# A change to a kernel

A Trainium2 kernel in raw Bass. Each change is traced through the code before it is run; then its result is given, and at the end why.

## The inputs

From the reference program:

~~~python
D_MODEL = 1024
BATCH = 1
SEQ = 1024
DEPTH = 2
CTX_LEN = 256
GRID_W = 64
ROPE_BASE = 10000.0
Q_BLOCK = 128
RMS_EPS = 1e-6
LN_EPS = 1e-5
A_WIDTH = 512
A_KERNEL = 31
B_HEADS = 4
B_HEAD_DIM = 64
B_V_DIM = 2 * B_HEAD_DIM
B_QK_COLS = B_HEADS * 2 * B_HEAD_DIM
B_WIDTH = B_HEADS * B_V_DIM
AB_IN = 2 * A_WIDTH + 2 * B_QK_COLS + B_WIDTH
AB_OUT = A_WIDTH + B_WIDTH
C_HEADS = 16
C_NOPE = 64
C_ROPE = 32
C_V = 64
C_Q_RANK = 768
C_KV_RANK = 256
C_IN = C_Q_RANK + C_KV_RANK + C_ROPE
FFN_HIDDEN = 2816
FFN_KERNEL = 3
N_EVEN = (DEPTH + 1) // 2
N_ODD = DEPTH // 2
kernel_name = 'hybrid_conv_diffattn_mla_dit_trunk'
_drawn_inputs = setup_inputs
def setup_inputs(seed: int = 0) -> dict:
    key = jax.random.key(seed)
    ks = iter(jax.random.split(key, 40))
    def nrm(shape, scale):
        return jax.random.normal(next(ks), shape, jnp.float32) * scale
    def gain(shape):
        return 1.0 + nrm(shape, 0.05)
    D = D_MODEL
    F = FFN_HIDDEN
    return {
        'x': nrm((BATCH, SEQ, D), 1.0),
        'c': nrm((BATCH, D), 1.0),
        'ctx': nrm((BATCH, CTX_LEN, D), 1.0),
        'c_ctx': nrm((D,), 1.0),
        'ada_w': nrm((DEPTH, D, 6 * D), 0.5 * D ** -0.5),
        'ada_b': nrm((DEPTH, 6 * D), 0.02),
        'norm_mix_pre': gain((DEPTH, D)),
        'norm_mix_post': gain((DEPTH, D)),
        'norm_ffn_pre': gain((DEPTH, D)),
        'norm_ffn_post': gain((DEPTH, D)),
        'ffn_w_up': nrm((DEPTH, D, 2 * F), D ** -0.5),
        'ffn_conv_w': nrm((DEPTH, FFN_KERNEL, F), FFN_KERNEL ** -0.5),
        'ffn_conv_b': nrm((DEPTH, F), 0.02),
        'ffn_w_down': nrm((DEPTH, F, D), F ** -0.5),
        'ab_w_in': nrm((N_EVEN, D, AB_IN), D ** -0.5),
        'a_conv_w': nrm((N_EVEN, A_KERNEL, A_WIDTH), A_KERNEL ** -0.5),
        'a_conv_b': nrm((N_EVEN, A_WIDTH), 0.02),
        'a_ln_g': gain((N_EVEN, A_WIDTH)),
        'a_ln_b': nrm((N_EVEN, A_WIDTH), 0.02),
        'b_lambda': nrm((N_EVEN, 4, B_HEAD_DIM), 0.1),
        'b_subln': gain((N_EVEN, B_V_DIM)),
        'ab_w_out': nrm((N_EVEN, AB_OUT, D), AB_OUT ** -0.5),
        'c_w_in': nrm((N_ODD, D, C_IN), D ** -0.5),
        'c_q_norm': gain((N_ODD, C_Q_RANK)),
        'c_kv_norm': gain((N_ODD, C_KV_RANK)),
        'c_w_uq': nrm((N_ODD, C_Q_RANK, C_HEADS * (C_NOPE + C_ROPE)), C_Q_RANK ** -0.5),
        'c_w_ukv': nrm((N_ODD, C_KV_RANK, C_HEADS * (C_NOPE + C_V)), C_KV_RANK ** -0.5),
        'c_w_out': nrm((N_ODD, C_HEADS * C_V, D), (C_HEADS * C_V) ** -0.5),
    }
def setup_inputs(seed=0):
    import zlib
    import numpy as np
    out = dict(_drawn_inputs(seed))
    spreads = {}
    factors = {'norm_mix_pre': 3.671,
     'norm_ffn_post': 2.856,
     'ffn_conv_b': 7.992,
     'a_conv_b': 7.653,
     'a_ln_g': 5.226,
     'a_ln_b': 8.0,
     'b_lambda': 7.274,
     'b_subln': 3.791,
     'c_q_norm': 8.0,
     'c_kv_norm': 3.805}
    for name, (base, spread) in spreads.items():
        noise = np.random.default_rng([zlib.crc32(name.encode()), seed]).standard_normal(out[name].shape)
        drawn = base * np.exp(spread * noise) if base else spread * noise
        out[name] = jnp.asarray(drawn.astype(out[name].dtype))
    for name, factor in factors.items():
        out[name] = (out[name] * factor).astype(out[name].dtype)
    return out
~~~

## The kernel

This version passes the check below. Parts that the changes do not touch are left out, as marked.

~~~python
import math
from collections import namedtuple
from contextlib import ExitStack, contextmanager
import numpy as np
import concourse.bass as bass
from concourse import mybir
F32 = mybir.dt.float32
F32R = mybir.dt.float32r
ALU = mybir.AluOpType
ACT = mybir.ActivationFunctionType
AX = mybir.AxisListType
P = 128
# ... lines 13 to 16 left out
SEQ = 1024
CTX = 256
T = SEQ + CTX
XT = SEQ // P
TT = T // P
# ... lines 22 to 27 left out
B_HEADS = 4
B_DIM = 64
LAMBDA_INIT = 0.8 - 0.6 * math.exp(-0.3 * 0)
C_HEADS = 16
C_NOPE = 64
# ... lines 33 to 38 left out
FT = FFN // P
# ... lines 40 to 43 left out
    def __init__(self, sem, ahead=0, step=1):
        self.sem, self.ahead, self.step = sem, ahead, step
# ... lines 46 to 48 left out
def stage(nc, name, signals, ahead=(), inherited=()):
    ahead = dict(ahead)
    handles = [nc.alloc_semaphore(name=f"{name}_{n}") for n in signals]
# ... lines 52 to 54 left out
    nc.clear_and_free_semaphores(handles + list(inherited))
# ... lines 56 to 75 left out
        self.first, self.groups, self.width, self.ks, self.ring = first, groups, width, ks, ring
# ... lines 77 to 94 left out
        src = self.ada_w[layer].rearrange("(k p) n -> p k n", p=P)
# ... lines 96 to 136 left out
class TokenTail:
# ... lines 138 to 188 left out
    def store_x(self, sp, turn, dst):
        s = self.s
        sp.wait_ge(s.x_new.sem, turn + 1)
        sp.dma_start(dst, self.x[:, turn % 3, :]).then_inc(self.x_stored[turn % 3].sem, 16)
# ... lines 193 to 291 left out
class FirstHead:
    LOADS = 6
    def __init__(self, nc, ctx):
        self.q, self.k_hi, self.k_lo = (ctx.enter_context(nc.sbuf_tensor(f"da_first_{n}", [P, 2, T], F32R))
                                        for n in ("q", "k_hi", "k_lo"))
# ... lines 297 to 302 stand in the diff
def load_heads(sp, qk, h, q, k_hi, k_lo, signal):
    rows = B_HEADS * 2 * B_DIM
# ... lines 305 to 311 left out
class FirstInputs:
    def __init__(self, nc, ctx, head):
        self.raw = ctx.enter_context(nc.sbuf_tensor("ab_raw", [P, 2, KD, P], F32))
        self.w_hi, self.w_lo = head.pieces(head.k_hi), head.pieces(head.k_lo)
# ... lines 316 to 333 left out
def first_norm(nc, inputs, silu, consts, squares, c, c_ctx, ada_w, ada_b, gain, x, ctx_rows, w_in):
# ... lines 335 to 338 left out
    with ExitStack() as ctx:
# ... lines 340 to 346 left out
        x_t = sb("x", [P, TT, D])
# ... lines 348 to 353 left out
        turned = ctx.enter_context(nc.psum_tensor("norm_turned", [P, 2, 2, BANK], F32))
# ... lines 355 to 484 left out
def project_conv_diff(nc, inputs, head, lam_vecs, h_hi, h_lo, conv_out, qk, v_rows, w_in, conv_w, conv_b, cos, sin, turn):
# ... lines 486 to 496 left out
    with ExitStack() as ctx:
# ... lines 498 to 515 left out
        qk_stored, v_stored = [s.qk0_stored, s.qk1_stored], [s.v0_stored, s.v1_stored]
# ... lines 517 to 527 left out
        def _(sp):
# ... lines 529 to 549 left out
            sp.dma_start(rows[:, 0:SEQ], src[:, 0:SEQ]).then_inc(head.conv_stored, 16)
            sp.dma_start(rows[:, SEQ:T], src[:, SEQ + HALO:T + HALO]).then_inc(head.conv_stored, 16)
        @block.scalar
        def _(act):
# ... lines 554 to 561 left out
            def hi(piece, dst):
                if piece >= 2:
                    act.wait_ge(raw_in[piece % 2].sem, 16 * (piece // 2))
                act.activation(dst, raw[:, piece % 2, :, :], ACT.Copy).then_inc(s.hi_done.sem, 1)
# ... lines 566 to 585 left out
            def first_step(i):
# ... lines 587 to 589 left out
                if i >= 2:
                    act.wait_ge(s.conv_stored.sem, 32 * (i - 1))
# ... lines 592 to 631 left out
            def values(t):
# ... lines 633 to 635 left out
                if t >= 2:
                    act.wait_ge(v_stored[t % 2].sem, 16 * (t // 2))
# ... lines 638 to 753 left out
        def _(pool):
            def store_conv(i):
                pool.wait_ge(s.conv_done.sem, i + 1)
                rows, src = conv_out[i * P:(i + 1) * P, :], conv[:, i % 2, :]
                pool.dma_start(rows[:, 0:SEQ], src[:, 0:SEQ]).then_inc(s.conv_stored.sem, 16)
                pool.dma_start(rows[:, SEQ:T], src[:, SEQ + HALO:T + HALO]).then_inc(s.conv_stored.sem, 16)
# ... lines 760 to 763 left out
                pool.wait_ge(s.qk_lo_done.sem, n + 1)
                pool.dma_start(qk[1][n * P:(n + 1) * P, :], qk_t[:, j, :]).then_inc(qk_stored[j].sem, 16)
# ... lines 766 to 772 stand in the diff
                if i >= 2:
                    store_conv(i - 2)
# ... lines 775 to 778 left out
            for t in range(2, TT):
                if t == 4:
                    store_conv(AT - 2)
                store_v(t)
# ... lines 783 to 789 stand in the diff
                i, part = divmod(piece, 4)
                j = piece % 2
# ... lines 792 to 803 left out
            def turned(i, j):
                n = i * 2 + j
                pe.wait_ge(s.copied.sem, n + 1)
                if n:
                    pe.wait_ge(s.sin_part.sem, n)
                for c in range(2):
                    mm = pe.matmul(turn_ps[:, c, :], turn[:, :], qk_t[:, j, c * BANK:(c + 1) * BANK],
                                   start=True, stop=True)
                mm.then_inc(s.turned.sem, 1)
# ... lines 813 to 849 left out
def bare_stage(nc, name, signals):
    handles = {n: nc.alloc_semaphore(name=f"{name}_{n}") for n in signals}
# ... lines 852 to 875 left out
class FirstLatents:
# ... lines 877 to 880 left out
    def __init__(self, nc, ctx, y_sum, gates, post, pre, x_old, x_new):
# ... lines 882 to 891 left out
        self.handles = [nc.alloc_semaphore(name=f"lat_{n}") for n in self.SIGNALS]
# ... lines 893 to 964 left out
class FirstWeights:
# ... lines 966 to 970 left out
        src = self.w_up.rearrange("(k p) (two f) -> p k two f", p=P, two=2)[:, :, self.GATE, 0:P]
        sp.dma_start(raw.rearrange("p (k n) -> p k n", n=P), src).then_inc(signal, 16)
    def split(self, dve, raw, loaded, rounded, done):
        dve.wait_ge(loaded, 16)
# ... lines 975 to 1156 left out
        self.groups, self.tiles = groups, sum(groups)
# ... lines 1158 to 1269 left out
def ffn_halved(nc, name, tokens, begun, plain, order, operands, prepared, lines, temps, sums, s_rows, acts, y_sum, banks,
# ... lines 1271 to 1273 left out
    N = 2 * PAIRS
    PL, PV = plain, plain // 2
    LAST = 7 * (N - PL)
# ... lines 1277 to 1298 left out
    items = [(g, f) for g in range(len(groups)) for f in range(FT)]
    def begins(g):
        return sum(groups[:g])
    with ExitStack() as ctx:
# ... lines 1303 to 1436 left out
        def _(act):
# ... lines 1438 to 1522 left out
            def split_down(j):
# ... lines 1524 to 1526 left out
                for i in range(2):
                    r = LAST + 2 + 2 * j + i
                    if j < 2:
                        act.wait_ge(s.step, r - 3 if r - 4 != LAST else r - 4)
# ... lines 1531 to 1551 left out
        def _(dve):
# ... lines 1553 to 1564 left out
            def join(n, f, t, a, b, done):
# ... lines 1566 to 1573 left out
                for i, (at_acc, m, col) in enumerate(pieces(t)):
                    dst = gate[f][:, col:col + m] if n % 2 == 0 else temps[f][:, at_acc:at_acc + m]
# ... lines 1576 to 1810 left out
        self.turned, self.product = [], []
# ... lines 1812 to 1822 left out
def diff_attention(nc, head, joined, o_heads, qk, v_rows, ident, silu, mod, ada_w, ada_b, ada_first):
    KT = T // P
    UNITS = [(u, 0) for u in range(XT)] + [(u, XT) for u in range(XT, TT)]
    NU = len(UNITS)
    ALL = B_HEADS * NU
# ... lines 1828 to 1833 left out
    def groups(n):
        first = unit(n)[1]
        return [list(range(a, min(a + 4, KT))) for a in range(first, KT, 4)]
# ... lines 1837 to 1841 left out
    def pair_at(n):
        p = (n - QP - 1) // QP
        return p if n % QP == 1 and 0 <= p < ALL // QP else None
    turn_fills, product_fill, ada_fill, released = [], [], [], []
    for n in range(ALL + QP):
        if n < ALL:
# ... lines 1848 to 1857 left out
    copies_before = [sum(map(len, turn_fills[:n + 1])) for n in range(ALL)]
    with ExitStack() as ctx:
        def sb(label, shape, dt=F32):
            return ctx.enter_context(nc.sbuf_tensor(f"da_{label}", shape, dt))
        q_st = [head.q, sb("q_stacked", [P, 2, T], F32R)]
        k_hi = [head.k_hi, sb("k_hi", [P, 2, T], F32R)]
        k_lo = [head.k_lo, sb("k_lo", [P, 2, T], F32R)]
# ... lines 1865 to 1869 left out
        lam_t = head.lam
# ... lines 1871 to 1874 left out
        t_ps = ctx.enter_context(nc.psum_tensor("da_turned", [P, 2, BANK], F32))
        s = ctx.enter_context(stage(nc, "da", [
# ... lines 1877 to 1883 stand in the diff
                       lambda g: t_ps[:, ada_fill[g] % 2, 0:D // 4], joined.mod_rows)
        block = ctx.enter_context(nc.Block())
        NEG_MAX, SUMS, INVERSE, FACTOR = 0, 2, 4, 6
        @block.sync
        def _(sp):
# ... lines 1889 to 1893 left out
            def values(h):
                if h >= 2:
                    sp.wait_ge(s.o_full.sem, (h - 1) * PAIRS)
# ... lines 1897 to 1902 stand in the diff
            m.load(sp, 1)
# ... lines 1904 to 1926 left out
        def _(act):
# ... lines 1928 to 1951 left out
            for n in range(ALL):
                if n + 1 < ALL:
# ... lines 1954 to 1956 left out
        def _(dve):
# ... lines 1958 to 1974 left out
            def combine(n):
                first, st = unit(n)[1] * P, stats[:, n % 4, :]
                a, b = e1[:, n % 3, first:T], e2[:, n % 2, first:T]
                dve.wait_ge(s.exp1.sem, n + 1)
                dve.wait_ge(s.exp2.sem, n + 1)
                dve.reciprocal(st[:, INVERSE:INVERSE + 2], st[:, SUMS:SUMS + 2]).then_inc(s.inverse.sem, 1)
                dve.wait_ge(s.inverse.sem, n + 1)
                dve.scalar_tensor_tensor(out=st[:, FACTOR:FACTOR + 1], in0=st[:, INVERSE + 1:INVERSE + 2],
                                         scalar=lam_small[:, 5:6], in1=st[:, SUMS:SUMS + 1], op0=ALU.mult,
                                         op1=ALU.mult).then_inc(s.factor.sem, 1)
                dve.wait_ge(s.factor.sem, n + 1)
                dve.scalar_tensor_tensor(out=a, in0=b, scalar=st[:, FACTOR:FACTOR + 1], in1=a, op0=ALU.mult,
                                         op1=ALU.add).then_inc(s.p_done.sem, 1)
            def output(pair):
# ... lines 1989 to 1991 left out
                dve.tensor_tensor(o_t[:, pair % 2, :], t_ps[:, product_fill[pair] % 2, 0:QP * P], pt[:, pair % 2, KT, :], ALU.mult)\
# ... lines 1993 to 2002 stand in the diff
                    m.add(dve, window(n - 1))
# ... lines 2004 to 2016 left out
        def _(pe):
            def scores(n, half):
# ... lines 2019 to 2021 left out
                if n == 0 and half == 0:
                    pe.wait_ge(head.loaded, 16 * head.LOADS)
                elif n % NU == 0 and half == 0:
                    pe.wait_ge(qk_in[j].sem, 16 * head.LOADS * (n // NU // 2 + j))
# ... lines 2026 to 2039 left out
            def turned(n, at):
                f, group = turn_fills[n][at], groups(n)[at]
                if at == 0:
                    pe.wait_ge(s.p_done.sem, n + 1)
                free(f)
                for g, kt in enumerate(group):
                    mm = pe.transpose(t_ps[:, f % 2, g * P:(g + 1) * P], e1[:, n % 3, kt * P:(kt + 1) * P],
                                      ident[:, :])
                if group[-1] == KT - 1:
                    g = len(group)
                    mm = pe.transpose(t_ps[:, f % 2, g * P:(g + 1) * P],
                                      stats[:, n % 4, INVERSE:INVERSE + 1].broadcast_to([P, P]), ident[:, :])
                mm.then_inc(s.t_full.sem, 1)
# ... lines 2053 to 2063 left out
                scores(0, half)
            for half in range(2):
# ... lines 2066 to 2075 stand in the diff
                    free(ada_fill[window(n)])
                    m.product(pe, window(n))
class JoinInputs:
    SIGNALS = ["uo0_in", "uo1_in", "small_in", "cols_in", "gates_in", "w0_in", "w1_in", "w2_in", "w3_in", "w4_in", "w5_in",
               "w6_in", "w7_in", "tail_stored", "last_row_stored"]
    def __init__(self, nc, ctx, conv_out, o_heads, ln_g, ln_b, subln, w_out, gate_rows, scale_rows, shift_rows, pre_gain,
# ... lines 2082 to 2095 left out
        self.handles = [nc.alloc_semaphore(name=f"out0_{n}") for n in self.SIGNALS]
# ... lines 2097 to 2100 left out
    def store_tails(self, sp):
        pairs, s = TT // QP, self.signals
        for at in (pairs - 2, pairs - 1):
# ... lines 2104 to 2110 left out
        for src, a in ((self.conv_out, 0), (self.o_heads, AT)):
# ... lines 2112 to 2142 left out
def join_project(nc, joined, y_hi, y_lo, post_gain, x_old, x_new, ident, first, more_hi, more_lo, even_ps, sums_ps, first_acc,
                 first_tokens):
    AT = A_WIDTH // P
    N = TT
# ... lines 2147 to 2153 left out
    with ExitStack() as ctx:
# ... lines 2155 to 2177 left out
        uo_in, w_in, loaded = joined.uo_in, joined.w_in, joined.signals
# ... lines 2179 to 2186 left out
        def _(sp):
# ... lines 2188 to 2206 left out
            sp.wait_ge(loaded.tail_stored.sem, 32)
# ... lines 2208 to 2210 left out
            for t in range(1, N + 1):
                inputs(t + 2)
                if t == N - 1:
                    sp.wait_ge(x_stored[(N - 3) % 3].sem, 16 * ((N - 3) // 3 + 1))
                    sp.wait_ge(s.h_done.sem, N - 2)
                    first.load(sp, first_raw, s.first_in.sem)
# ... lines 2217 to 2220 left out
            sp.wait_ge(loaded.last_row_stored.sem, 32)
# ... lines 2222 to 2317 left out
        def _(act):
# ... lines 2319 to 2378 left out
            act.wait_ge(loaded.small_in.sem, 48)
# ... lines 2380 to 2403 left out
        def _(dve):
# ... lines 2405 to 2439 left out
            def prepare():
                dve.wait_ge(loaded.cols_in.sem, 80)
# ... lines 2442 to 2446 left out
                dve.wait_ge(loaded.gates_in.sem, 32)
# ... lines 2448 to 2485 left out
            dve.wait_ge(loaded.small_in.sem, 48)
# ... lines 2487 to 2503 left out
            for t in range(N + 3):
                normalise(t + 1)
                centre(t + LEAD)
                if t == N:
                    dve.wait_ge(s.y_full.sem, N)
                    first.split(dve, first_raw, s.first_in.sem, s.first_hi.sem, s.first_lo.sem)
# ... lines 2510 to 2547 left out
def project_out(nc, name, y_hi, y_lo, tokens, weights, post, pre, x_old, x_new, ident, begun, late, third):
    N = tokens // P
# ... lines 2550 to 2552 left out
    with ExitStack() as ctx:
# ... lines 2554 to 2558 left out
        turned = ctx.enter_context(nc.psum_tensor(f"{name}_turned", [P, 2, BANK], F32))
        h_rows = ctx.enter_context(nc.sbuf_tensor(f"{name}_h_rows", [P, 2, KD, P], F32))
        tail = TokenTail(nc, ctx, name, s, post, pre, 2 if tokens > SEQ else 1, N, ident, None, turned, True)
        first_in = [s.first0_in, s.first1_in, s.first2_in]
# ... lines 2563 to 2573 left out
        def _(sp):
# ... lines 2575 to 2578 left out
            for t in range(N):
                if t == N - 1:
                    sp.wait_ge(s.w_used.sem, 1)
                    for h in range(begun.loads):
                        begun.load_up(sp, h, first_in[h].sem)
# ... lines 2584 to 2639 left out
        def _(act):
# ... lines 2641 to 2657 left out
            def first_split(b):
                f, kh = divmod(b, 2)
                act.wait_ge(first_in[kh].sem, 16)
# ... lines 2661 to 2768 left out
    N = TT
# ... lines 2770 to 2783 left out
    def groups(t):
        return ((0, 0, 4), (1, 4, LT), (2, LT, LT + 1)) if t < XT else ((1, QT, LT), (2, LT, LT + 1))
# ... lines 2786 to 2805 left out
        turned = ctx.enter_context(nc.psum_tensor("lat_turned", [P, 2, BANK], F32))
# ... lines 2807 to 3040 left out
def load_head(sp, h, q, k, q_parts, k_parts, signal):
    for dst, src in ((k[0], k_parts[0]), (q[0], q_parts[0]), (q[1], q_parts[1]), (k[1], k_parts[1])):
        sp.dma_start(dst[0:C_NOPE, :].bitcast(F32), src[h * C_NOPE:(h + 1) * C_NOPE, :]).then_inc(signal, 16)
    first = C_HEADS * C_NOPE + h * C_ROPE
    for dst, src in zip(q, q_parts):
        sp.dma_start(dst[C_NOPE:C_NOPE + C_ROPE, :].bitcast(F32), src[first:first + C_ROPE, :]).then_inc(signal, 16)
def load_positions(sp, k, k_parts, signal):
    for dst, src in zip(k, k_parts):
# ... lines 3049 to 3055 stand in the diff
    k_chunks, q_chunks = token_chunks(T), token_chunks(SEQ)
    GROUP = 4
    GROUPS = C_HEADS // GROUP
    KV_W, Q_W = GROUP * 2 * C_V, GROUP * HD
    KP = len(k_chunks)
    KH, QT = C_HEADS // 2, 3 * GROUPS
    WSLOTS = 3
    items = [("k", 0), ("kpe", 0)] + [("k", j) for j in range(1, KH)] + [("v", t) for t in range(TT)]
# ... lines 3064 to 3070 stand in the diff
    def rests_before(n):
        return sum(has_rest[m] for m in range(n % 2, n, 2))
    at_pe = [n for n, (kind, _) in enumerate(items) if kind == "pe"]
    with ExitStack() as ctx:
# ... lines 3075 to 3078 left out
        wkv_hi, wkv_lo = (sb(f"wkv_{n}", [P, KK, 2, C_HEADS * C_V], F32R) for n in ("hi", "lo"))
# ... lines 3080 to 3090 left out
        s = ctx.enter_context(stage(nc, "up", [
            "x0_in", "x1_in", "w0_in", "w1_in", "tables_in", "pe_in", "x_hi", "x_split", "w_hi", "w_split", "full",
            "pe_step", "pe_sum", "q_copied", "q_turned", "q_step", "q_sum", "tile_hi", "tile_split",
            "hi_done", "lo_done", "hi0_stored", "hi1_stored", "lo0_stored", "lo1_stored"], inherited=(first_w_in,)))
# ... lines 3095 to 3108 left out
        def q_raw(m):
            g, r = divmod(m, 3)
            heads = w_raw[:, g % 2, :].rearrange("p (k h c) -> p k h c", k=CK, c=HD)
            if r == 0:
                return heads[:, :, :, C_NOPE:HD]
            return heads[:, :, 2 * (r - 1):2 * r, 0:C_NOPE]
        def q_half(w, m):
            return w[:, m % WSLOTS, :, :].rearrange("p k (h c) -> p k h c", c=C_ROPE if m % 3 == 0 else C_NOPE)
# ... lines 3117 to 3119 left out
        def _(sp):
# ... lines 3121 to 3151 left out
            for item in (("k", 0), ("kpe", 0), ("pe", 0), ("nope", 0)):
                n = items.index(item)
                sp.wait_ge(hi_stored[n % 2].sem, 16 * (n // 2 + 1))
                sp.wait_ge(lo_stored[n % 2].sem, 16 * (rests_before(n) + 1))
# ... lines 3156 to 3165 stand in the diff
                pe.wait_ge(s.q_copied.sem, g + 1)
                if g:
                    pe.wait_ge(s.q_step.sem, 2 * g)
                for a, n in q_chunks:
                    mm = pe.matmul(turn_ps[:, a:a + n], turn[:, :], q_t[:, g % 2, a:a + n], start=True, stop=True)
                mm.then_inc(s.q_turned.sem, 1)
            def bank_read(n):
                kind, j = items[n]
                if kind == "kpe":
                    pe.wait_ge(s.pe_step.sem, 1)
                elif kind == "v":
                    pe.wait_ge(s.hi_done.sem, n + 1)
                elif kind == "pe":
                    pe.wait_ge(s.q_copied.sem, j + 1)
                else:
                    pe.wait_ge(s.lo_done.sem, rests(n))
            for n, (kind, j) in enumerate(items):
# ... lines 3183 to 3194 left out
                elif kind == "kpe":
# ... lines 3196 to 3199 left out
                elif kind == "v":
                    pe.wait_ge(s.w_split.sem, GROUPS)
                    rows = slice(j * P, (j + 1) * P)
                    for a, width in token_chunks(C_HEADS * C_V):
# ... lines 3204 to 3220 left out
        def _(act):
# ... lines 3222 to 3233 left out
            def q_weights(m):
                g = m // 3
# ... lines 3236 to 3242 stand in the diff
            def rounded(n, src, width, rows=P, scale=1.0):
# ... lines 3244 to 3250 left out
            for n, (kind, j) in enumerate(items):
# ... lines 3252 to 3261 left out
                elif kind == "v":
                    room(n)
                    act.activation(out_hi[:, n % 2, 0:C_HEADS * C_V].bitcast(F32), src[:, 0:C_HEADS * C_V], ACT.Copy)\
# ... lines 3265 to 3267 left out
                    elif j < CK + WSLOTS:
                        q_weights(j - CK)
                else:
                    m = tile_of(kind, j)
                    if kind == "pe":
                        if j >= 2:
                            act.wait_ge(s.lo_done.sem, rests(at_pe[j - 2]))
# ... lines 3275 to 3284 left out
        def _(dve):
# ... lines 3286 to 3295 left out
            def q_weights(m):
# ... lines 3297 to 3299 left out
                if m % 3 == 2:
# ... lines 3301 to 3307 stand in the diff
            kv_weights(0)
# ... lines 3309 to 3311 left out
            for n, (kind, j) in enumerate(items):
# ... lines 3313 to 3315 left out
                if kind == "k":
                    room(n)
                    dve.tensor_tensor(out[:, 0:T], src[:, 0:T], hi[:, 0:T], ALU.subtract)\
                       .then_inc(s.lo_done.sem, 1)
                    if j < 2:
                        kv_weights(2 + j)
                elif kind == "kpe":
# ... lines 3323 to 3333 left out
                    dve.tensor_tensor(out[0:C_ROPE, 0:T], pe_t[:, :], hi[0:C_ROPE, 0:T], ALU.subtract)\
                       .then_inc(s.lo_done.sem, 1)
                elif kind == "v":
                    if j < CK:
                        latents(KP + j)
                    elif j < CK + WSLOTS:
                        q_weights(j - CK)
                else:
                    m = tile_of(kind, j)
                    if m % 3 == 1:
# ... lines 3344 to 3352 left out
                        dve.tensor_tensor(out_lo[:, (n - 1) % 2, 0:SEQ], turned,
                                          out_hi[:, (n - 1) % 2, 0:SEQ].bitcast(F32), ALU.subtract)\
                           .then_inc(s.lo_done.sem, 1)
                    if kind == "nope":
                        room(n)
                        dve.scalar_tensor_tensor(out=out[:, 0:SEQ], in0=src[:, 0:SEQ], scalar=SCALE,
                                                 in1=hi[:, 0:SEQ], op0=ALU.mult, op1=ALU.subtract)\
                           .then_inc(s.lo_done.sem, 1)
# ... lines 3361 to 3363 left out
        def _(pool):
            for n, (kind, j) in enumerate(items[:N - LAST]):
                hi, lo = (x[:, n % 2, :].bitcast(F32) for x in (out_hi, out_lo))
                pool.wait_ge(s.hi_done.sem, n + 1)
                if kind == "v":
                    pool.dma_start(v_rows[j * P:(j + 1) * P, :], hi[:, 0:C_HEADS * C_V])\
                        .then_inc(hi_stored[n % 2].sem, 16)
                    continue
                if kind in ("k", "kpe"):
                    dst, width = k_parts, T
                    first, rows = (j * P, P) if kind == "k" else (C_HEADS * C_NOPE, C_ROPE)
                else:
                    dst, width, rows = q_parts, SEQ, P
                    first = j * P if kind == "nope" else C_HEADS * C_NOPE + j * P
                pool.dma_start(dst[0][first:first + rows, :], hi[0:rows, 0:width]).then_inc(hi_stored[n % 2].sem, 16)
                pool.wait_ge(s.lo_done.sem, rests(n))
                pool.dma_start(dst[1][first:first + rows, :], lo[0:rows, 0:width]).then_inc(lo_stored[n % 2].sem, 16)
            for m in range(2):
# ... lines 3382 to 3388 stand in the diff
    PAIRS = UNITS // 2
    PER_HEAD = XT // 2
    chunks = token_chunks(T)
    groups = (range(0, 4), range(4, 8), range(8, KT))
# ... lines 3393 to 3407 left out
    with ExitStack() as ctx:
        def sb(label, shape, dt=F32):
            return ctx.enter_context(nc.sbuf_tensor(f"mla_{label}", shape, dt))
        qs = q_first, [sb(f"q_{n}", [HD, SEQ], F32R) for n in ("hi", "lo")]
        ks = k_first, [sb(f"k_{n}", [HD, T], F32R) for n in ("hi", "lo")]
# ... lines 3413 to 3420 left out
        inv = sb("inv", [P, UNITS])
        s_ps = ctx.enter_context(nc.psum_tensor("mla_scores", [P, 2, 3 * BANK], F32))
# ... lines 3423 to 3429 stand in the diff
        @block.sync
        def _(sp):
            def head(h):
# ... lines 3433 to 3435 left out
            def values(h):
                if h >= 2:
                    sp.wait_ge(s.o_done.sem, (h - 1) * PER_HEAD)
# ... lines 3439 to 3444 stand in the diff
            head(1)
            values(1)
            for h in range(2, C_HEADS):
                head(h)
# ... lines 3449 to 3454 left out
        def _(pe):
            def scores(n, c):
# ... lines 3457 to 3459 left out
                if c == 0:
                    if n == 0:
                        pe.wait_ge(first_in, 16 * FIRST_LOADS)
                    elif t == 0:
# ... lines 3464 to 3475 left out
            def bank_free(f):
# ... lines 3477 to 3481 left out
                if at == PRODUCT:
                    pe.wait_ge(s.o_done.sem, pair)
# ... lines 3484 to 3486 left out
                if (unit, group) in by_vector:
                    pe.wait_ge(s.copied_vector.sem, vector)
                else:
                    pe.wait_ge(s.copied_scalar.sem, scalar)
            def turned(n, g):
                f = fill(n, g)
                if g == 0:
                    pe.wait_ge(s.exp.sem, n + 1)
                bank_free(f)
                for m, kt in enumerate(groups[g]):
                    mm = pe.transpose(t_ps[:, f % 2, m * P:(m + 1) * P], e[:, n % E_SLOTS, kt * P:(kt + 1) * P],
                                      ident[:, :])
                if n % 2 and g == 2:
                    pe.wait_ge(s.inv_spread.sem, n // 2 + 1)
                    mm = pe.transpose(t_ps[:, f % 2, 2 * P:3 * P], inv_rows[:, n // 2 % 2, :], ident[:, :])
                mm.then_inc(s.t_full.sem, 1)
            def product(pair):
# ... lines 3504 to 3507 left out
                pe.wait_ge(s.copied_vector.sem, vector)
                pe.wait_ge(s.copied_scalar.sem, scalar)
# ... lines 3510 to 3540 left out
        def _(act):
# ... lines 3542 to 3549 left out
            def turn_copy(n, g):
# ... lines 3551 to 3558 left out
                ins.then_inc(s.copied_scalar.sem, 1)
# ... lines 3560 to 3569 left out
        def _(dve):
# ... lines 3571 to 3576 left out
            def turn_copy(n, g):
# ... lines 3578 to 3581 left out
                dve.tensor_copy(pt[:, n // 2 % 2, n % 2, group[0]:group[-1] + 1, :],
                                t_ps[:, f % 2, 0:len(group) * P].rearrange("p (k n) -> p k n", n=P))\
                   .then_inc(s.copied_vector.sem, 1)
# ... lines 3585 to 3587 left out
            def output(p):
                f = product_fill(p)
                dve.wait_ge(s.t_full.sem, fills(f))
                if p >= 2:
                    dve.wait_ge(s.y_done.sem, p - 1)
# ... lines 3593 to 3597 left out
                ins.then_inc(s.o_done.sem, 1)
# ... lines 3599 to 3611 left out
        def _(pool):
# ... lines 3613 to 3620 left out
            for p in range(PAIRS):
                if p + 1 < PAIRS:
                    if p:
                        pool.wait_ge(s.y_done.sem, p)
# ... lines 3625 to 3630 left out
                pool.wait_ge(s.o_done.sem, p + 1)
                pool.tensor_copy(hi, src).then_inc(s.y_rounded.sem, 1)
                pool.wait_ge(s.y_rounded.sem, p + 1)
                pool.tensor_tensor(lo, src, hi.bitcast(F32), ALU.subtract).then_inc(s.y_done.sem, 1)
# ... lines 3635 to 3638 left out
def trunk(nc, i, consts, ropes, out):
# ... lines 3640 to 3646 left out
        first = (layer * 6 + part) * D
# ... lines 3648 to 3650 left out
    with ExitStack() as ctx:
        def sb(label, shape, dt=F32):
            return ctx.enter_context(nc.sbuf_tensor(label, shape, dt))
        ident, turn_a, turn_c = (sb(n, [P, P]) for n in ("ident", "turn_a", "turn_c"))
        silu = sb("silu", [P, KD, BLOCK])
        heads = ExitStack()
        head = FirstHead(nc, heads)
# ... lines 3658 to 3677 left out
        with ExitStack() as layer0:
# ... lines 3679 to 3695 left out
            first_w_in = nc.alloc_semaphore(name="first_w_in")
# ... lines 3697 to 3743 left out
        q_parts = [scratch(f"mla_q_{part}", C_HEADS * (C_NOPE + C_ROPE), SEQ) for part in ("hi", "lo")]
        k_parts = [scratch(f"mla_k_{part}", C_HEADS * C_NOPE + C_ROPE, T) for part in ("hi", "lo")]
        mla_v = scratch("mla_v", T, C_HEADS * C_V)
        with ExitStack() as layer1:
            first_head = ExitStack()
# ... lines 3749 to 3763 stand in the diff
            with nc.sbuf_tensor("upper1_hi", [P, 2, D], F32R) as upper_hi, nc.sbuf_tensor("upper1_lo", [P, 2, D], F32R) as upper_lo:
# ... lines 3765 to 3838 left out
~~~

## The check

Each version is built for the chip and then run in the instruction-level simulator with its race detector on. The run must end, and the outputs must be finite and agree with the reference within bounds. A version can fail by a data race, a semaphore race, a deadlock, NaN or inf, wrong values, a read of memory that it has not written, or a refusal by the build. The simulator fills memory that was never written with NaN and refuses most reads of bytes that still belong to an earlier tile.

## Change 1, to the kernel above

~~~diff
--- before.py
+++ after.py
@@ -297,6 +297,7 @@
         self.lam = ctx.enter_context(nc.sbuf_tensor("da_lam", [P, 4, B_DIM], F32))
         self.loaded = nc.alloc_semaphore(name="first_head_in")
         self.conv_stored = nc.alloc_semaphore(name="last_conv_stored")
+        self.v_stored = nc.alloc_semaphore(name="last_v_stored")
     def pieces(self, tensor):
         return tensor[:, :, :].rearrange("p a t -> p (a t)")[:, 0:2 * KD * P]\
             .rearrange("p (j k n) -> p j k n", j=2, n=P)
@@ -766,7 +767,7 @@
             def store_v(t):
                 pool.wait_ge(s.v_copied.sem, t + 1)
                 pool.dma_start(v_rows[t * P:(t + 1) * P, :], v_t[:, (t % 2) * BANK:(t % 2 + 1) * BANK])\
-                    .then_inc(v_stored[t % 2].sem, 16)
+                    .then_inc(head.v_stored if t == TT - 1 else v_stored[t % 2].sem, 16)
             for i in range(AT):
                 if i:
                     store_qk(i - 1, 1)
@@ -783,7 +784,7 @@
             pool.wait_ge(s.conv_stored.sem, 32 * (AT - 1))
             for j in range(2):
                 pool.wait_ge(qk_stored[j].sem, 32 * AT)
-                pool.wait_ge(v_stored[j].sem, 16 * TT // 2)
+                pool.wait_ge(v_stored[j].sem, 16 * len(range(j, TT - 1, 2)))
         @block.tensor
         def _(pe):
             def product(piece, between=None):
@@ -1877,7 +1878,7 @@
             "qk0_in", "qk1_in", "v0_in", "v1_in", "lam_step", "lam_exp", "lam_done",
             "s1_full", "s2_full", "max1", "max2", "exp1", "exp2", "inverse", "factor", "p_done",
             "t_full", "t_copied", "o_full", "o_out", "o0_stored", "o1_stored"] + Modulation.SIGNALS,
-            inherited=(head.loaded, head.conv_stored)))
+            inherited=(head.loaded, head.conv_stored, head.v_stored)))
         qk_in, v_in = [s.qk0_in, s.qk1_in], [s.v0_in, s.v1_in]
         o_stored = [s.o0_stored, s.o1_stored]
         m = Modulation(nc, ctx, "da", s, silu, mod, ada_w, ada_b, ada_first, ADA_GROUPS, D // 4, KD, 1,
@@ -1897,6 +1898,7 @@
                 sp.dma_start(v[:, h % 2, :, :], v_rows.rearrange("(t p) n -> p t n", p=P)[:, :, h * P:(h + 1) * P])\
                   .then_inc(v_in[h % 2].sem, 16)
             sp.wait_ge(head.conv_stored, 32)
+            sp.wait_ge(head.v_stored, 16)
             values(0)
             m.load(sp, 0)
             next_head(1)
@@ -1993,10 +1995,10 @@
                    .then_inc(s.o_out.sem, 1)
             maxima(0)
             for n in range(ALL + QP + 1):
+                if n < ALL:
+                    combine(n)
                 if n + 1 < ALL:
                     maxima(n + 1)
-                if n < ALL:
-                    combine(n)
                 if n and pair_at(n - 1) is not None:
                     output(pair_at(n - 1))
                 if n and window(n - 1) is not None:
@@ -2066,10 +2068,10 @@
                 scores(1, half)
             for n in range(ALL + QP):
                 for at in range(3):
+                    if n < ALL and at < len(groups(n)):
+                        turned(n, at)
                     if n + 2 < ALL and at < 2:
                         scores(n + 2, at)
-                    if n < ALL and at < len(groups(n)):
-                        turned(n, at)
                 if pair_at(n) is not None:
                     product(pair_at(n))
                 if window(n) is not None:
@@ -3049,7 +3051,7 @@
         sp.dma_start(dst[C_NOPE:C_NOPE + C_ROPE, :].bitcast(F32),
                      src[C_HEADS * C_NOPE:C_HEADS * C_NOPE + C_ROPE, :]).then_inc(signal, 16)
 def project_heads(nc, q_parts, k_parts, v_rows, cq, ckv_t, k_pe, k_tail, w_first, first_w_in, w_uq, w_ukv, cos, sin, turn, q_first, k_first, first_in,
-                  last_stored):
+                  last_stored, rope_stored):
     CK, KK = C_Q_RANK // P, C_KV_RANK // P
     HD = C_NOPE + C_ROPE
     SCALE = HD ** -0.5
@@ -3064,7 +3066,7 @@
     for g in range(GROUPS):
         items += [("pe", g), ("nope", 2 * g), ("nope", 2 * g + 1)]
     N = len(items)
-    LAST = 2
+    LAST = 3
     has_rest = [kind != "v" for kind, _ in items]
     def rests(n):
         return sum(has_rest[:n + 1])
@@ -3156,10 +3158,11 @@
             load_positions(sp, k_first, k_parts, first_in)
             load_head(sp, 0, q_first, k_first, q_parts, k_parts, first_in)
             for n in range(N - LAST, N):
-                first = items[n][1] * P
+                first = items[n][1] * P + (C_HEADS * C_NOPE if items[n][0] == "pe" else 0)
                 for dst, src, done, value in ((q_parts[0], out_hi, s.hi_done, n + 1), (q_parts[1], out_lo, s.lo_done, rests(n))):
                     sp.wait_ge(done.sem, value)
-                    sp.dma_start(dst[first:first + P, :], src[:, n % 2, 0:SEQ].bitcast(F32)).then_inc(last_stored, 16)
+                    sp.dma_start(dst[first:first + P, :], src[:, n % 2, 0:SEQ].bitcast(F32))\
+                      .then_inc(rope_stored if items[n][0] == "pe" else last_stored, 16)
         @block.tensor
         def _(pe):
             def turned(g):
@@ -3236,7 +3239,10 @@
                 act.wait_ge(w_in[g % 2].sem, 16 * ((GROUPS + g + 1) // 2))
                 act.activation(q_half(wq_hi, m), q_raw(m), ACT.Copy).then_inc(s.tile_hi.sem, 1)
             def room(n):
-                if n >= 2:
+                if n - 2 >= N - LAST:
+                    act.wait_ge(rope_stored, 32)
+                    act.wait_ge(s.lo_done.sem, rests(n - 2))
+                elif n >= 2:
                     act.wait_ge(hi_stored[n % 2].sem, 16 * (n // 2))
                     if has_rest[n - 2]:
                         act.wait_ge(s.lo_done.sem, rests(n - 2))
@@ -3301,7 +3307,9 @@
                     dve.wait_ge(s.tile_split.sem, m + 1)
                     dve.sem_inc(s.w_split.sem, 1)
             def room(n):
-                if rests_before(n):
+                if n - 2 >= N - LAST:
+                    dve.wait_ge(rope_stored, 32)
+                elif rests_before(n):
                     dve.wait_ge(lo_stored[n % 2].sem, 16 * rests_before(n))
                 dve.wait_ge(s.hi_done.sem, n + 1)
             latents(0)
@@ -3382,7 +3390,7 @@
                 pool.wait_ge(hi_stored[m].sem, 16 * len(range(m, N - LAST, 2)))
                 pool.wait_ge(lo_stored[m].sem, 16 * sum(has_rest[m:N - LAST:2]))
 def latent_attention(nc, y_hi, y_lo, q_parts, k_parts, v_rows, ident, w_raw, w_out, v_home, rows_home, q_first, k_first, first_in,
-                     last_stored):
+                     last_stored, rope_stored):
     HD = C_NOPE + C_ROPE
     KT = TT
     UNITS = C_HEADS * XT
@@ -3423,7 +3431,7 @@
         t_ps = ctx.enter_context(nc.psum_tensor("mla_turned", [P, 2, BANK], F32))
         s = ctx.enter_context(stage(nc, "mla", [
             "pe_in", "qk0_in", "qk1_in", "v0_in", "v1_in", "w_in", "s_full", "max", "exp", "inverted", "inv_spread", "t_full",
-            "copied_vector", "copied_scalar", "o_done", "y_rounded", "y_done"], inherited=[first_in, last_stored]))
+            "copied_vector", "copied_scalar", "o_done", "y_rounded", "y_done"], inherited=[first_in, last_stored, rope_stored]))
         qk_in, v_in = (s.qk0_in, s.qk1_in), (s.v0_in, s.v1_in)
         QK_LOADS = 6
         block = ctx.enter_context(nc.Block())
@@ -3439,6 +3447,7 @@
                 sp.dma_start(v[:, h % 2, :, :],
                              v_rows.rearrange("(t p) n -> p t n", p=P)[:, :, h * C_V:(h + 1) * C_V])\
                   .then_inc(v_in[h % 2].sem, 16)
+            sp.wait_ge(rope_stored, 32)
             sp.wait_ge(last_stored, 64)
             values(0)
             load_positions(sp, ks[1], k_parts, s.pe_in.sem)
@@ -3749,15 +3758,15 @@
             q_first, k_first = ([first_head.enter_context(nc.sbuf_tensor(f"{name}_first_{part}", [C_NOPE + C_ROPE, n],
                                                                      F32R, side="right")) for part in ("hi", "lo")]
                                 for name, n in (("q", SEQ), ("k", T)))
-            first_in, last_stored = (nc.alloc_semaphore(name=n) for n in ("first_in", "last_stored"))
+            first_in, last_stored, rope_stored = (nc.alloc_semaphore(name=n) for n in ("first_in", "last_stored", "rope_stored"))
             project_heads(nc, q_parts, k_parts, mla_v, cq, ckv_t, k_pe, k_tail, w_first,
                           first_w_in, i.c_w_uq[0], i.c_w_ukv[0], ropes[2], ropes[3],
-                          turn_c, q_first, k_first, first_in, last_stored)
+                          turn_c, q_first, k_first, first_in, last_stored, rope_stored)
             y_hi = layer1.enter_context(nc.sbuf_tensor("y_hi1", [P, KD, SEQ], F32R))
             y_lo = layer1.enter_context(nc.sbuf_tensor("y_lo1", [P, KD, SEQ], F32R))
             w_raw = layer1.enter_context(nc.sbuf_tensor("out1_raw", [P, KD, D], F32))
             latent_attention(nc, y_hi, y_lo, q_parts, k_parts, mla_v, ident, w_raw, i.c_w_out[0], ckv_t, w_first, q_first,
-                             k_first, first_in, last_stored)
+                             k_first, first_in, last_stored, rope_stored)
             first_head.close()
             kept.close()
             ring_hi, ring_lo = (layer1.enter_context(nc.sbuf_tensor(f"ring1_{n}", [P, 2, D], F32R)) for n in ("hi", "lo"))
~~~

### Trace

1. The hunks, in order.
 - `FirstHead`: new semaphore `head.v_stored`.
 - `store_v`: tile `t == TT - 1` increments `head.v_stored` in place of `v_stored[1]`.
 - Pool's final wait: `16 * len(range(j, TT - 1, 2))`.
 - `diff_attention`: `head.v_stored` joins `inherited`; SP waits 16 on it before `values(0)`.
 - DVE loop: `combine(n)` moves ahead of `maxima(n + 1)`.
 - PE loop: `turned(n, at)` moves ahead of `scores(n + 2, at)`.
 - `project_heads`: parameter `rope_stored`; `LAST` 2 becomes 3; SP's row offset and signal for "pe"; new branches in both `room` functions.
 - `latent_attention`: parameter, inherited semaphore, SP wait of 32.
 - `trunk`: allocates and passes the name.

2. Counts of the v stores. TT = 1280/128 = 10. Slot 0 stores t = 0,2,4,6,8, and `len(range(0, 9, 2))` = 5, so 80. Slot 1 stores t = 1,3,5,7 on `v_stored[1]`, and `len(range(1, 9, 2))` = 4, so 64. t = 9 puts 16 on `head.v_stored`. Does ScalarE still get its increments? `act.wait_ge(v_stored[t % 2].sem, 16 * (t // 2))` at t = 9 asks for 64 on slot 1, supplied by t = 1,3,5,7; at t = 8 it asks for 64 on slot 0, supplied by 0,2,4,6. Every wait is reachable.

3. Who reads the late DRAM rows? `v_rows` is read in `values(h)` on SP. The calls follow `sp.wait_ge(head.v_stored, 16)`. The Trainium skill's DMA page states that only the full 16 means that all data has landed, and this semaphore has one DMA, so the wait is exact. Its clear comes with the "da" stage's handles, as for `head.conv_stored`, after the wait.

4. Whose bytes does the late store still read? The second half of `v_t`. A tensor of `diff_attention` at that address is a hazard only if the store is still in flight and an engine not behind SP's wait writes it. Writes from SP after that line, such as `next_head(1)` into the second q and k slots, are ordered. The allocations of `v_t` and of most "da" tensors are left out, so no overlap can be shown; this stays an open risk and not a finding.

5. DVE reorder. The sequence is now maxima(0), combine(0), maxima(1), combine(1), maxima(2). Can `combine(n)` wait on something that needs maxima(n+1)? It waits for `s.exp1` and `s.exp2` at n+1, which are the exponentials of unit n, and these need the maxima of unit n, issued one trip before. The printed waits form no cycle. ScalarE's loop body is left out, so its order of exponentials and copies is not confirmed: if unit n+1's first exponential stood before unit n's second, this order would stall. Nothing printed shows that.

6. PE reorder, trip n = 0. Scores 0 and 1 are issued before the loop. `turned(0, 0)` waits `p_done` 1, from combine(0), whose scores exist. Then `scores(2, 0)`; its bank must be released by unit 1's exponential, which needs maxima(1), now issued right after combine(0). A middle trip, n = 20: `turned(20, 0)` waits `p_done` 21; before combine(20), DVE has done the add for trip 18, whose product PE issued in trip 18. No cycle.

7. `free(f)` in the reordered loop. If the bank two fills back held the product of trip n-1, it is released by `output(pair_at(n - 1))`, which DVE runs after combine(n) and maxima(n+1). Maxima(n+1) needs scores(n+1), issued in PE trip n-1. If it held a turned group of n-1 or n, its copy depends on transposes already issued. The order of fills among turned, product and ada is unchanged, so the precomputed fill numbers hold. At the last trips `n + 2 < ALL` drops the scores and `turned` runs to ALL-1, as before.

8. Slot reuse after the reorder. `e2[:, n % 2]` for n+1 overwrites what combine(n-1) read; maxima(n+1) still stands later on DVE than combine(n-1). `e1[:, n % 3]` for n+1 overwrites what `turned(n - 2)` read; scores(n+1), in trip n-1, still follows it on PE. `stats[:, n % 4]` has even more distance. Moving maxima and scores later only strengthens these orders.

9. Does `combine(0)` read `lam_small[:, 5:6]` before it is written? It is now DVE's next work after `maxima(0)`. Its writes and waits are in left-out lines; no printed line puts them after this point.

10. Items in `project_heads`. k 8, kpe 1, v 10, then 4 × 3, so N = 31. The last three are n = 28 ("pe", 3), 29 ("nope", 6), 30 ("nope", 7). Pool now handles 0..27: 14 hi stores per parity, matching `len(range(m, N - LAST, 2))`; the lo sum uses the same slice.

11. SP's row for n = 28: 3·128 + 16·64 = 1408, rows 1408..1535 of 16·96 = 1536, the same as pool's formula for "pe". The source is 128 rows of `out_hi[:, 0, 0:SEQ]`, then of `out_lo`. Waits are `hi_done` 29 and `lo_done` rests(28). Both increment `rope_stored`: 32. Items 29 and 30 give four on `last_stored`: 64, as awaited.

12. Slots. Item 30 shares slot 0 with 28, a case that LAST = 2 did not have. ScalarE's `room(30)`: n-2 = 28 ≥ 28, so it waits `rope_stored` 32 and `lo_done` rests(28). DVE's `room(30)` waits 32, then `hi_done` 31. Both overwrites follow the two completed stores; the total of 32 leaves no mixed count. room(28) asks `hi_stored[0]` ≥ 224, which is 14 pool stores; room(29) asks 224 on slot 1, also 14. `rests_before(29)` covers pool's items only.

13. Can these waits hang? ScalarE at item 30 waits for SP, which first passes `load_head` and waits up to item 20: `hi_stored[0]` ≥ 176, eleven stores by pool. SP then needs lo of 28, which DVE writes in item 29's branch as `out_lo[:, (n-1) % 2, ...]`, before room(30). No part depends on item 30.

14. Readers of the late query rows. Rows 1408..1535 belong to heads 12..15; `load_head` for head 0 reads rope rows 1024..1055, from ("pe", 0), which SP awaited. Later heads load after SP's waits of 32 and 64. `rope_stored` is cleared only with the "mla" stage, and each signature and call carries the name.

15. Weighing. All printed counts close, and no cycle appears in the reordered loops. The riskiest new access is item 30's write of slot 0, closed by `act.wait_ge(rope_stored, 32)` and `dve.wait_ge(rope_stored, 32)`. What remains is the unseen address of `v_t` (a data race, if anything) and ScalarE's unseen order (a deadlock). The forecast is that the version passes.

Verdict before the run: it passes the check (chance of passing: 75 in 100).

### Result

The version passed the check. It also gave the right result on a Trainium2 chip.

## Why change 1 passed

A near version deadlocked:

~~~text
DeadlockException: Deadlock detected!
simulate(): machine quiescent with 5 timeline(s) still parked — deadlock:
  Core 0: ACT is stuck at I-18817 (EventSemaphore, just before kernel.py:3247): up_hi0_stored (Sem120) is 224 and must be >= 240. Everything found on this core that adds to it has run; PL I-19058 (DMACopy, kernel.py:3380) is the last in program order.
  Core 0: DVE is stuck at I-18969 (EventSemaphore, just before kernel.py:3360): up_lo0_stored (Sem122) is 144 and must be >= 160. Everything found on this core that adds to it has run; PL I-19060 (DMACopy, kernel.py:3382) is the last in program order.
[cut]
~~~

From that version to this one (the hunks that bear on the fault; 5 others are left out):

~~~diff
--- before.py
+++ after.py
@@ -3162,5 +3162,6 @@
                 for dst, src, done, value in ((q_parts[0], out_hi, s.hi_done, n + 1), (q_parts[1], out_lo, s.lo_done, rests(n))):
                     sp.wait_ge(done.sem, value)
-                    sp.dma_start(dst[first:first + P, :], src[:, n % 2, 0:SEQ].bitcast(F32)).then_inc(last_stored, 16)
+                    sp.dma_start(dst[first:first + P, :], src[:, n % 2, 0:SEQ].bitcast(F32))\
+                      .then_inc(rope_stored if items[n][0] == "pe" else last_stored, 16)
         @block.tensor
         def _(pe):
@@ -3239,5 +3240,8 @@
                 act.activation(q_half(wq_hi, m), q_raw(m), ACT.Copy).then_inc(s.tile_hi.sem, 1)
             def room(n):
-                if n >= 2:
+                if n - 2 >= N - LAST:
+                    act.wait_ge(rope_stored, 32)
+                    act.wait_ge(s.lo_done.sem, rests(n - 2))
+                elif n >= 2:
                     act.wait_ge(hi_stored[n % 2].sem, 16 * (n // 2))
                     if has_rest[n - 2]:
@@ -3304,5 +3308,7 @@
                     dve.sem_inc(s.w_split.sem, 1)
             def room(n):
-                if rests_before(n):
+                if n - 2 >= N - LAST:
+                    dve.wait_ge(rope_stored, 32)
+                elif rests_before(n):
                     dve.wait_ge(lo_stored[n % 2].sem, 16 * rests_before(n))
                 dve.wait_ge(s.hi_done.sem, n + 1)
~~~

Setting `LAST = 3` moves item 28, ("pe", 3), from Pool's stores to SP's. Item 30 reuses slot 0 of `out_hi` and `out_lo`, so its writers must await item 28's stores, which Pool no longer counts.

The near version kept the old waits. Pool's loop, `items[:N - LAST]`, ends at 27, so `hi_stored[0]` receives 14 stores, 224; ScalarE's `16 * (n // 2)` at n = 30 asks for 240. Even items with a rest before 30 are 0, 2, 4, 6, 8, 20, 22, 24, 26, 28: ten, so DVE asks for 160. Pool gives nine, 144. These are the message's four numbers, and it says that everything that adds to either semaphore has run.

The passing version sends item 28's two stores to `rope_stored`, and both `room` functions take `n - 2 >= N - LAST` there and wait for 32. That is the total of both DMAs, so it means that both have landed: the Trainium skill's DMA page says only the full increment shows that data has landed. ScalarE and DVE then overwrite slot 0 safely. The deciding rule comes from the code: a wait must count the increments of whichever queue now does the store. The message confirms it.

The trace in hindsight. The forecast was right. Step 12 decided it: it ran `room(30)` with 28 ≥ 28 and found the 32 on `rope_stored`, the place where the near version stopped. Steps 10, 11 and 13 recount correctly: N = 31, 14 Pool stores per parity, row 1408, SP's 176. 

Steps 4, 5 and 9 rested on left-out lines: `v_t`'s address, ScalarE's order, the writes of `lam_small`. Steps 6 and 7 also leaned on unprinted bank releases. The pass settles these doubts for the simulator, with no race, hang or unwritten read found; the chip run shows the right result only.

To carry over. When the last items of a store loop move to another queue, recount each slot-reuse wait for items two places later: a count derived from the item index still includes stores that the old queue no longer makes.
